# A change to a kernel

A Trainium2 kernel in raw Bass. Each change is traced through the code before it is run; then its result is given, and at the end why.

## The inputs

From the reference program:

~~~python
D_MODEL = 2048
BATCH = 1
SEQ = 256
DEPTH = 1
N_MEM = 256
D_MIX = D_MODEL
D_DELTA = D_MIX // 2
D_CONV = D_MIX - D_DELTA
DN_HEADS = 8
DN_HEAD_DIM = D_DELTA // DN_HEADS
DN_CONV_W = 4
DN_CHUNK = 64
CF_CONV_W = 31
XA_HEADS = 4
XA_HEAD_DIM = D_MODEL // XA_HEADS
D_FF = 4 * D_MODEL
EPS = 1e-6
D_IN = 4 * D_DELTA + 2 * DN_HEADS + 2 * D_CONV
GRID_W = 64
CTX_LEN = 256
MLA_HEADS = 8
MLA_NOPE = 128
MLA_ROPE = 64
MLA_V = 128
MLA_Q_RANK = 512
MLA_KV_RANK = 512
MLA_SCALE = (MLA_NOPE + MLA_ROPE) ** -0.5
ROPE_BASE = 10000.0
NA_HEADS = 4
NA_HEAD_DIM = 128
NA_KH = 8
NA_KW = 16
NA_SCALE = NA_HEAD_DIM ** -0.5
FN_GROUPS = 4
FN_CH = 128
MLA_WIDTH = MLA_HEADS * MLA_V
NA_WIDTH = NA_HEADS * NA_HEAD_DIM
FN_WIDTH = FN_GROUPS * FN_CH
MIX_WIDTH = MLA_WIDTH + NA_WIDTH + FN_WIDTH
IN_SPLITS = (MLA_Q_RANK, MLA_KV_RANK, MLA_ROPE, NA_WIDTH, NA_WIDTH, NA_WIDTH, FN_WIDTH)
IN_COLS = sum(IN_SPLITS)
D_FF_2 = 5632
CONV_W = 3
Q_BLOCK = 128
_drawn_inputs = setup_inputs
def setup_inputs(seed=0):
    out = dict(first_inputs(seed))
    for name, value in second_inputs(seed + 1).items():
        if name != "x":
            out[name + "_2"] = value
    return out
def setup_inputs(seed=0):
    import zlib
    import numpy as np
    out = dict(_drawn_inputs(seed))
    spreads = {}
    factors = {'norm_mix_g': 3.246,
     'dn_norm_g': 6.69,
     'cf_dw_b': 3.19,
     'cf_ln_g': 5.701,
     'cf_ln_b': 6.518,
     'norm_xa_g': 8.0,
     'norm_mem_g': 8.0,
     'norm_mlp_g': 3.243,
     'g_attn_2': 8.0,
     'g_ffn_2': 4.246,
     'g_q_2': 8.0,
     'g_kv_2': 8.0,
     'na_rpb_2': 8.0,
     'conv_b_2': 4.895,
     'g_final_2': 2.783}
    for name, (base, spread) in spreads.items():
        noise = np.random.default_rng([zlib.crc32(name.encode()), seed]).standard_normal(out[name].shape)
        drawn = base * np.exp(spread * noise) if base else spread * noise
        out[name] = __import__('jax').numpy.asarray(drawn.astype(out[name].dtype))
    for name, factor in factors.items():
        out[name] = (out[name] * factor).astype(out[name].dtype)
    return out
~~~

## The kernel

This version passes the check below. Parts that the changes do not touch are left out, as marked.

~~~python
import numpy as np
from contextlib import ExitStack
import concourse.bass as bass
from concourse import mybir
from concourse.alu_op_type import AluOpType as ALU
F32 = mybir.dt.float32
F32R = mybir.dt.float32r
ACT = mybir.ActivationFunctionType
AX = mybir.AxisListType
ds = bass.ds
P = 128
D = 2048
T = 256
DC = D // P
# ... lines 15 to 17 left out
DN_H, DN_TAPS, CF_TAPS = 8, 4, 31
XA_H = 4
# ... lines 20 to 23 left out
LC = LAT // P
# ... lines 25 to 30 left out
SLOT = 1024
RAW_N, SPL_N, MOD_N = 8, 4, 2
NCOL = 256
LAG = 3
class Phase:
    def __init__(self, name, nblocks, chunks, per_body=2, per_slot=4, ncol=NCOL, flip=False, mod=0):
        self.name, self.nblocks, self.chunks, self.flip, self.mod = name, nblocks, chunks, flip, mod
        self.K, self.per_slot, self.ncol = per_body, per_slot, ncol
        self.iters = nblocks // per_body
        self.slots_per_block = -(-chunks // per_slot)
        self.S = self.slots_per_block * per_body
        self.slots = self.slots_per_block * nblocks
FF1_ROUNDS = 4
# ... lines 44 to 50 stand in the diff
    ]
    for r in range(FF1_ROUNDS):
        out += [Phase(f"w1_{r}", 8, DC, mod=1), Phase(f"w2_{r}", 8, DC, mod=1)]
    for who in ("c", "x"):
        out += [Phase("ckv_" + who, 2, DC), Phase("nak_" + who, 2, DC), Phase("nav_" + who, 2, DC, flip=True)]
        if who == "x":
            out += [Phase("cq", 2, DC), Phase("naq", 2, DC), Phase("fn", 2, DC)]
        out += [Phase("kr_" + who, 1, DC, per_body=1, per_slot=8, ncol=P)]
    for who in ("c", "x"):
        out += [Phase("kn_" + who, 4, LC, per_body=4), Phase("v_" + who, 4, LC, per_body=4, flip=True)]
    out += [Phase("qn", 4, LC, per_body=4), Phase("qr", 2, LC, per_body=2)]
    out += [Phase("wout2", 8, DC)]
    for r, n in enumerate(FF2_ROUNDS):
        out += [Phase(f"up_{r}", n, DC, per_body=2 if n % 2 == 0 else 1)]
        out += [Phase(f"down_{r}", 8, n, per_body=2 if n == 16 else 8)]
    slot = block = mod = 0
    mod_block = {1: MOD_CTX, 2: 0}
    for ph in out:
        ph.slot0, ph.block0 = slot, block
        ph.mod0 = mod
        if ph.mod:
            ph.mod_block0 = mod_block[ph.mod]
            mod_block[ph.mod] += ph.iters
# ... lines 74 to 82 left out
PH, N_SLOTS = phases()
MOD_BLOCKS = [ph.mod_block0 + i for ph in PH.values() if ph.mod for i in range(ph.iters)]
def columns(parts):
    at, out = 0, {}
# ... lines 87 to 102 left out
def build(nc, x_t, mem_t, ctx_t, stream, mods, pvec, eye, cmix, catt, na_bias, na_mask, out_t):
    es = ExitStack()
    with es:
# ... lines 106 to 114 left out
        tmp = sb("tmp", [P, DC, T])
# ... lines 116 to 124 left out
        with ExitStack() as first:
            modraw = sb("modraw", [P, MOD_N, SLOT], stack=first)
            modacc = sb("modacc", [P, 4, NCOL], stack=first)
            with ExitStack() as mixer:
                qkvT = sb("qkvT", [P, 24, T], stack=mixer)
                zT = sb("zT", [P, 8, T], stack=mixer)
                cin = sb("cin", [P, 8, T + CF_TAPS - 1], stack=mixer)
# ... lines 132 to 134 left out
            with ExitStack() as mlp:
                hid = sb("hid", [P, 2, DC, T], F32R, stack=mlp)
        with ExitStack() as second:
            cq = sb("cq", [P, LC, T], stack=second)
# ... lines 139 to 163 left out
        bank = [es.enter_context(nc.psum_tensor(f"bank{i}", [P, 512], F32)) for i in range(8)]
        def b2(k):
            return bank[k][:, :].rearrange("p (a b) -> p a b", a=2)
        def b4(k):
            return bank[k][:, :].rearrange("p (a b) -> p a b", a=4)
        def par(name, k=0, n=1):
            return pv[:, PV[name][0] + k:PV[name][0] + k + n] if isinstance(k, int) else pv[:, ds(k + PV[name][0], n)]
# ... lines 171 to 179 left out
        block_free = sem("block_free")
        ev_a = sem("ev_a")
        ev_v = sem("ev_v")
        act_step = sem("act_step")
        dve_step = sem("dve_step")
# ... lines 185 to 193 left out
        act_ready = sem("act_ready")
        gate_pe, gate_act, gate_dve = sem("gate_pe"), sem("gate_act"), sem("gate_dve")
# ... lines 196 to 200 left out
        probs_t, probs_c, heads, head_hi = sem("probs_t"), sem("probs_c"), sem("heads"), sem("head_hi")
# ... lines 202 to 208 left out
        EV0 = 1
        EV_UP = 1
        FREE = 2
        class Counts:
            def __init__(self, eng):
                self.eng, self.base = eng, {}
            def at(self, s, n):
                v = n + self.base.get(s.name, 0)
                if not isinstance(v, int) or v > 0:
                    self.eng.wait_ge(s, v)
            def end(self, s, n):
                self.base[s.name] = self.base.get(s.name, 0) + n
        class Chain:
# ... lines 222 to 227 left out
            def tick(self, ins):
                ins.then_inc(self.s, 1)
                self.n += 1
            def now(self):
                return self.i * self.per + self.n
            def loop(self, i, per):
                self.n, self.i, self.per, self.mark = self.n - per, i, per, self.n
            def end(self, iters):
                assert self.n == self.mark, (self.n, self.mark)
                self.n, self.i, self.per = self.n + self.per * (iters - 1), 0, 0
        block = es.enter_context(nc.Block())
        def over(eng, ph, slot_of, evac_fn, chain, links, extra=None):
            ends = [(k + 1) * ph.slots_per_block - 1 + LAG for k in range(ph.K)]
# ... lines 241 to 243 left out
            def body(i, first, done):
                for j in range(ph.S):
                    if j >= done:
                        slot_fn(i, j)
                    if extra:
# ... lines 249 to 257 stand in the diff
                    chain.loop(i, links)
                    body(i, False, 0)
                chain.end(ph.iters)
            after = order[n + 1] if n + 1 < len(order) else None
            for j in range(LAG):
                if after and j < min(PRE, after.S):
# ... lines 264 to 270 stand in the diff
                sp.wait_ge(split_done, body * RAW_N + (j + 1))
                sp.dma_start(raw[:, j, :], stream[ds(body * RAW_N + j, 1), :, :].rearrange("a p n -> (a p) n")
                             ).then_inc(raw_in[j], 16)
            def load_mod(body, q):
                sp.wait_ge(mod_used, body * 4 + (q + 1))
                sp.dma_start(modraw[:, q % MOD_N, :], mods[ds(body * 4 + q, 1), :, :].rearrange("a p n -> (a p) n")
# ... lines 277 to 283 left out
            with_mod = PH["memk"].slot0 // RAW_N
# ... lines 285 to 290 left out
            sp.dma_start(out_t, tmp[:, :, :]).then_inc(stored, 16)
            sp.wait_ge(stored, 16)
        @block.gpsimd
        def _(pool):
            for dst, src in ((pv, pvec), (ident, eye[:, 0:P]), (ones, eye[:, P:2 * P]), (cz[:, 0:N_CM], cmix)):
                pool.dma_start(dst[:, :] if dst is not cz else dst, src).then_inc(params_in, 16)
# ... lines 297 to 301 left out
            pool.wait_ge(block_free, FREE + last.block0 + last.nblocks)
# ... lines 303 to 320 left out
            return b4(4 * hg + k)
        def attention_units(kind):
            return [(hd, mt) for hd in range({"cross": XA_H, "mla": MLA_H, "na": NA_H}[kind]) for mt in range(TT)]
        def key_tiles(kind):
            return TT if kind == "cross" else 2 * TT
# ... lines 326 to 332 stand in the diff
                        pe.wait_ge(block_free, i * ph.K + (ph.block0 + k + 1))
# ... lines 334 to 339 stand in the diff
                                for hf in range(ph.ncol // P if not ph.flip else TT):
                                    for n, (wx, ax) in enumerate(((whi, 0), (whi, 1), (wlo, 0))):
                                        if ph.flip:
                                            lhs = src[:, ax, c0 + kc, hf * P:(hf + 1) * P]
                                            rhs = wx[:, buf, ci * NCOL:(ci + 1) * NCOL]
                                        else:
                                            lhs = wx[:, buf, ci * ph.ncol + hf * P:ci * ph.ncol + (hf + 1) * P]
                                            rhs = src[:, ax, c0 + kc, :]
                                        mm = pe.matmul(b[:, hf * T:(hf + 1) * T], lhs, rhs,
                                                       start=(kc == 0 and hf == 0 and n == 0),
                                                       stop=(kc == ph.chunks - 1 and n == 2), skip_group_check=True)
                            mm.then_inc(slot_used, 1)
                            if ph.mod and j == 6:
                                mod_matmuls(ph, i)
                if ph.iters > 1:
                    with pe.Fori(0, ph.iters) as i:
                        body(i)
                else:
                    body(0)
            def mod_matmuls(ph, i):
                mb = i + ph.mod0
                pe.wait_ge(mod_used, mb * 4 + (4 + MOD_N))
                for w in range(ph.mod):
                    for hf in range(2):
                        for e in range(2):
                            mm = pe.matmul(bank[2][:, ds(i * 2 + (2 * ph.mod_block0 + 96 * w + hf), 1)], modacc[:, 2 * w + e, hf * P:(hf + 1) * P],
                                           ones[:, 0:1], start=(e == 0), stop=(e == 1), skip_group_check=True)
                mm.then_inc(mod_out, 1)
            def norm(chunks=DC):
                for q in range(chunks // 4):
                    c.at(squares, q + 1)
                    for k in range(4 * q, 4 * q + 4):
                        mm = pe.matmul(bank[3][:, 0:T], ones[:, :], tmp[:, k, :], start=(k == 0), stop=(k == chunks - 1))
                mm.then_inc(sums, 1)
                c.end(squares, chunks // 4)
# ... lines 375 to 380 stand in the diff
            norm()
            act_in(4)
            for mt in range(TT):
                for k in range(DC):
                    mm = pe.matmul(bank[3][:, 16 * mt:16 * mt + 16], tmp[:, k, mt * P:(mt + 1) * P],
                                   cc(CM, "w_ba")[:, 16 * k:16 * k + 16], start=(k == 0), stop=(k == DC - 1))
            mm.then_inc(gate_pe, 1)
            for name in ("glu", "qkv", "z"):
                phase(PH[name], act)
            def channel_sums(c0, s_, n):
                c.at(s_, n)
                for k in range(8):
                    mm = pe.matmul(bank[2][:, 0:T], ones[:, :], tmp[:, c0 + k, :], start=(k == 0), stop=(k == 7))
# ... lines 394 to 398 left out
            mm.then_inc(gate_pe, 1)
# ... lines 400 to 474 left out
                            mm = pe.matmul(bk(hg, 2)[:, n, :], KW[hg][:, n, :], VN[hg][:, n, :], start=True, stop=True)
                    mm.then_inc(dl_pe[hg], 1)
            for p in range(4):
                c.at(on_act, p // 2 + 1)
                pe.matmul(bank[4 + p][:, :], ones[:, :], tmp[:, 2 * p:2 * p + 2, :], start=True, stop=True).then_inc(on_pe, 1)
# ... lines 480 to 491 stand in the diff
                for u in range(len(units) + 2):
                    if u < len(units):
                        hd, mt = units[u]
                        tok = slice(mt * P, (mt + 1) * P)
                        b = bank[3 + u % 2]
                        if kind == "cross":
                            for k in range(XA_CH):
                                mm = pe.matmul(b[:, 0:T], tmp[:, XA_CH * hd + k, tok], memK[:, XA_CH * hd + k, :],
                                               start=(k == 0), stop=(k == XA_CH - 1))
                        elif kind == "na":
# ... lines 502 to 515 left out
                    if u >= 3 and u % 2 == 1:
                        hd = (u - 3) // 2
                        c.at(probs_c, u - 1)
                        if hd:
                            c.at(act_ready, hd)
                        pt = ev[:, :, :].rearrange("p a (b t) -> p (a b) t", b=2)
                        for cd in range(XA_CH if kind == "cross" else 1):
                            b = bank[cd // 2 if kind == "cross" else 0]
                            for k in range(kt):
                                if kind == "cross":
                                    val = memV[:, k, (XA_CH * hd + cd) * P:(XA_CH * hd + cd + 1) * P]
                                elif kind == "na":
                                    val = naV[:, k // 2, k % 2, hd * P:(hd + 1) * P]
                                else:
                                    val = mlaV[:, k // 2, k % 2, hd * P:(hd + 1) * P]
                                mm = pe.matmul(b[:, T * (cd % 2):T * (cd % 2) + T], val, pt[:, k, :],
                                               start=(k == 0), stop=(k == kt - 1))
                        mm.then_inc(heads, 1)
                c.end(probs, len(units))
# ... lines 535 to 557 stand in the diff
            act_in(NA_H)
            for g in range(FN_G):
                if g:
                    c.at(fn_act, 2 * g)
                for mt in range(TT):
# ... lines 563 to 571 left out
                if g:
                    c.at(act_ready, g)
                pe.matmul(bank[0][:, 0:T], cc(CA, "w_fnet")[:, g * P:(g + 1) * P], stat[:, 1, 0:T], start=True, stop=True).then_inc(heads, 1)
            act_in(FN_G)
            norm(LC)
            act_in(1)
# ... lines 578 to 580 left out
            act_in(1)
# ... lines 582 to 584 left out
            act_in(1)
# ... lines 586 to 588 left out
            for n in range(1 + MLA_H // 2):
                src = kr[:, 0, :] if n == 0 else qR[:, n - 1, :]
                pe.matmul(bank[3 + n][:, 0:T], cc(CA, "swap"), src, start=True, stop=True).then_inc(rope_pe, 1)
            c.at(rope_dve, 1 + MLA_H // 2)
            attention("mla")
# ... lines 594 to 606 stand in the diff
            c = Counts(sc)
            chain = Chain(sc, act_step)
            def slot(ph):
                def f(i, j):
                    at = ph.slot0 + j
                    sc.wait_ge(raw_in[at % RAW_N], i * (16 * (ph.S // RAW_N)) + 16 * (at // RAW_N + 1))
                    sc.wait_ge(slot_used, i * ph.S + (at + 1))
                    sc.activation(whi[:, at % SPL_N, :], raw[:, at % RAW_N, :], ACT.Copy).then_inc(hi_done, 1)
                return f
            def done(ph, n):
# ... lines 617 to 623 stand in the diff
                    return f
# ... lines 625 to 639 stand in the diff
                        ins = sc.activation(ev[:, 0, hf * T:(hf + 1) * T], b2(b)[:, hf, :], ACT.Copy,
                                            scale=par("dn_conv", n * 8 + (4 * hf + 3)))
                    ins.then_inc(ev_a, 1)
                    sc.wait_ge(block_free, n + (FREE + ph.block0 + 1))
# ... lines 644 to 656 stand in the diff
                    sc.wait_ge(block_free, n + (FREE + ph.block0 + 1))
                    chain(sc.activation(ev[:, 1, :], ev[:, 0, :], ACT.Square))
                    sc.activation(hid[:, 0, ds(n * 2, 2), :], ev[:, 1, :].rearrange("p (a b) -> p a b", a=2),
                                  ACT.Copy).then_inc(ev_a, 1)
# ... lines 661 to 667 stand in the diff
                            ins = sc.activation(ev[:, 0, hf * T:(hf + 1) * T], b2(b)[:, hf, :], ACT.Identity,
                                                scale=par("ff_conv", n * 6 + (6 * first + 3 * hf + 1)),
                                                bias=par("ff_b", n * 2 + (2 * first + hf)))
                        ins.then_inc(ev_a, 1)
                        sc.wait_ge(block_free, n + (FREE + ph.block0 + 1))
                        sc.activation(ev[:, 1, 0:T], ev[:, 0, 0:T], ACT.Silu).then_inc(ev_a, 1)
                    return f
                return make
            def phase(name, evac, links=0):
                over(sc, PH[name], slot, evac(PH[name]), chain, links)
            def before(name):
                sc.wait_ge(block_free, FREE + PH[name].block0)
            def norm(src, chunks=DC, c0=0, shift=None, split=True, at=0):
                for q in range(chunks // 4):
                    sc.activation(tmp[:, 4 * q:4 * q + 4, :], src[:, 4 * q:4 * q + 4, :], ACT.Square).then_inc(squares, 1)
                c.at(var, 1)
                sc.activation(stat[:, 0, T:2 * T], stat[:, 0, 0:T], ACT.Sqrt).then_inc(std, 1)
                c.end(var, 1)
                if split:
                    for q in range(chunks // 4):
                        c.at(normed, q + 1)
                        if shift is None:
                            ins = sc.activation(act[:, 0, c0 + 4 * q:c0 + 4 * q + 4, :], tmp[:, 4 * q:4 * q + 4, :], ACT.Copy)
                        else:
                            for k in range(4 * q, 4 * q + 4):
                                ins = sc.activation(act[:, 0, k, :], tmp[:, k, :], ACT.Identity, bias=modt[:, shift + k:shift + k + 1])
                        ins.then_inc(norm_hi, 1)
                    c.end(normed, chunks // 4)
            sc.wait_ge(params_in, 64)
            sc.activation(small[:, C_SILU:C_SILU + 2 * DC], pv[:, PV["c"][0]:PV["c_ctx"][1]], ACT.Silu).then_inc(mod_ready, 1)
# ... lines 698 to 704 stand in the diff
            c.at(gate_dve, 1)
            sc.activation(row(BETA).rearrange("p (a b) -> p a b", a=2),
                          bank[3][:, 0:32].rearrange("p (a b) -> p a b", a=2)[:, :, 0:8], ACT.Sigmoid)
            sc.activation(gt[:, EA, 0:8], par("a_log", 0, 8), ACT.Exp)
            chain(sc.activation(row(LN1), row(A1), ACT.Abs))
            chain(sc.activation(row(LN1), row(LN1), ACT.Exp, scale=-1.0))
# ... lines 711 to 713 left out
            sc.wait_ge(act_step, chain.n)
            square(0)
            square(1)
            c.at(gate_pe, 2)
# ... lines 718 to 722 left out
            sc.activation(tmp[:, 8:16, :], tmp[:, 0:8, :], ACT.Square).then_inc(cf_act, 1)
# ... lines 724 to 731 left out
            for q in range(2):
# ... lines 733 to 736 left out
                sc.activation(act[:, 0, 8 + 4 * q:12 + 4 * q, :], tmp[:, 8 + 4 * q:12 + 4 * q, :], ACT.Copy).then_inc(cf_act, 1)
# ... lines 738 to 782 left out
            for q in range(2):
                sc.activation(tmp[:, 4 * q:4 * q + 4, :], qkvT[:, 16 + 4 * q:20 + 4 * q, :], ACT.Square).then_inc(on_act, 1)
# ... lines 785 to 885 left out
            sc.wait_ge(block_free, FREE + PH["down_2"].block0 + PH["down_2"].nblocks)
            norm(h, split=False)
        @block.vector
        def _(ve):
            c = Counts(ve)
            chain = Chain(ve, dve_step)
            ve.memset(cin[:, :, 0:CF_TAPS - 1], 0.0).then_inc(split_done, RAW_N)
            ve.memset(small[:, 120:121], 0.0).then_inc(slot_used, SPL_N)
            ve.memset(small[:, 122:123], 0.0).then_inc(block_free, FREE)
            ve.memset(small[:, 123:124], 0.0).then_inc(ev_v, EV0)
            mod_mark = {}
            def mod_chunk(ph, i, k):
# ... lines 898 to 903 left out
                if k >= 2:
                    if (k - 2) % 4 == 3:
                        ve.wait_ge(mod_used, mb * 4 + ((k - 2) // 4 + 1 + MOD_N))
                    else:
                        ve.wait_ge(dve_step, mod_mark[k - 2])
                for w in range(ph.mod):
                    wt = modraw[:, q % MOD_N, (k % 4) * NCOL:(k % 4 + 1) * NCOL]
                    col = small[:, C_SILU + DC * w + k:C_SILU + DC * w + k + 1]
                    acc = modacc[:, 2 * w + k % 2, :]
                    if k < 2:
                        ins = ve.tensor_scalar(acc, wt, col, None, ALU.mult)
                    else:
                        ins = ve.scalar_tensor_tensor(acc, wt, col, acc, ALU.mult, ALU.add)
                if k % 4 == 3:
                    ins.then_inc(mod_used, 1)
                else:
                    chain.tick(ins)
                    mod_mark[k] = chain.now()
            def slot(ph):
                def f(i, j):
                    at = ph.slot0 + j
                    ks = MOD_AT[j] if ph.mod and j < len(MOD_AT) else ()
                    for k in ks[:1]:
                        mod_chunk(ph, i, k)
                    ve.wait_ge(hi_done, i * ph.S + (at + 1))
                    ve.tensor_tensor(wlo[:, at % SPL_N, :], raw[:, at % RAW_N, :], whi[:, at % SPL_N, :].bitcast(F32),
                                     ALU.subtract).then_inc(split_done, 1)
                    for k in ks[1:]:
                        mod_chunk(ph, i, k)
                return f
# ... lines 934 to 947 stand in the diff
                            else:
                                ins.then_inc(dve_step, 1)
                                chain.n += 1
                        if j < DN_TAPS - 1:
# ... lines 952 to 965 stand in the diff
                        else:
                            for hf in range(2):
                                o = h[:, ds(n * 2 + hf, 1), :]
                                ins = ve.scalar_tensor_tensor(o, b2(b)[:, hf:hf + 1, :], modt[:, ds(n * 2 + (gate + hf), 1)], o,
                                                              ALU.mult, ALU.add)
                            ins.then_inc(block_free, 1)
# ... lines 972 to 978 stand in the diff
                                     ALU.subtract).then_inc(ev_v, 1)
# ... lines 980 to 986 stand in the diff
                                o = ev[:, 0, hf * T + do.start:hf * T + do.stop]
                                ins = ve.scalar_tensor_tensor(o, b2(b)[:, hf, so], par("ff_conv", n * 6 + (6 * first + 3 * hf + j)), o,
                                                              ALU.mult, ALU.add)
                                if j == 2 and hf:
                                    ins.then_inc(block_free, 1)
                                else:
                                    ins.then_inc(dve_step, 1)
                                    chain.n += 1
                            if j == 0:
                                ve.wait_ge(dve_step, chain.i * chain.per + chain.n)
                        c.at(ev_a, n * 2 + 2)
                        chain(ve.tensor_tensor(ev[:, 1, T:2 * T], ev[:, 1, 0:T], ev[:, 0, T:2 * T], ALU.mult))
                        t = ev[:, 1:2, T:2 * T]
                        chain(ve.tensor_copy(hid[:, 0, ds(n, 1), :], t))
                        ve.tensor_tensor(hid[:, 1, ds(n, 1), :], t, hid[:, 0, ds(n, 1), :].bitcast(F32), ALU.subtract).then_inc(ev_v, 1)
                    return f
                return make
            def phase(name, evac, links=0, extra=None):
                ph = PH[name]
                over(ve, ph, slot, evac(ph), chain, links + (12 if ph.mod else 0), extra)
            def norm(src, gain, chunks=DC, c0=0, shift=None, into=None):
                c.at(sums, 1)
                ve.tensor_scalar(stat[:, 0, 0:T], bank[3][:, 0:T], 1.0 / (chunks * P), EPS, ALU.mult, ALU.add).then_inc(var, 1)
# ... lines 1010 to 1014 left out
                def lower(q):
                    c.at(norm_hi, q + 1)
                    if shift is None:
                        ks = slice(4 * q, 4 * q + 4)
                        ins = ve.tensor_tensor(act[:, 1, c0 + 4 * q:c0 + 4 * q + 4, :], tmp[:, ks, :],
                                               act[:, 0, c0 + 4 * q:c0 + 4 * q + 4, :].bitcast(F32), ALU.subtract)
                    else:
                        for k in range(4 * q, 4 * q + 4):
                            ins = ve.scalar_tensor_tensor(act[:, 1, k, :], tmp[:, k, :], modt[:, shift + k:shift + k + 1],
                                                          act[:, 0, k, :].bitcast(F32), ALU.add, ALU.subtract)
                    ins.then_inc(act_ready, 1)
                for q in range(chunks // 4):
                    for k in range(4 * q, 4 * q + 4):
                        ins = ve.scalar_tensor_tensor(dst[:, k, :], src[:, k, :], gain(k), stat[:, 1, 0:T], ALU.mult, ALU.mult)
# ... lines 1029 to 1032 left out
                if into is None:
                    lower(chunks // 4 - 1)
                    c.end(norm_hi, chunks // 4)
                return ins
            def g(name):
                return lambda k: par(name, k)
            ve.wait_ge(params_in, 64)
# ... lines 1040 to 1063 stand in the diff
            ins.then_inc(gate_dve, 1)
            c.at(gate_act, 1)
            chain(ve.scalar_tensor_tensor(gt[:, GC, :], gt[:, A1, :], 0.0, gt[:, LN1, :], ALU.max, ALU.add))
            for mt in range(TT):
                r = slice(8 * mt, 8 * mt + 8)
                ins = ve.scalar_tensor_tensor(gt[:, G, r], gt[:, GC, r], -1.0, gt[:, EA, 0:8], ALU.mult, ALU.mult)
            ins.then_inc(gate_dve, 1)
            c.at(cf_pe, 1)
            ve.tensor_scalar(stat[:, 0, 0:T], bank[2][:, 0:T], 1.0 / D_CONV, None, ALU.mult).then_inc(cf_dve, 1)
            c.at(cf_dve, 2)
            ve.tensor_tensor(tmp[:, 0:8, :], tmp[:, 0:8, :], stat[:, 0:1, 0:T].to_broadcast([P, 8, T]), ALU.subtract).then_inc(cf_dve, 1)
            c.at(cf_dve, 3)
            for p in range(9):
                if p < 8:
                    c.at(l2_pe, p + 1)
                    ve.tensor_scalar(stat[:, p % 2, :], bank[4 + p % 4][:, :], 1.0, EPS, ALU.mult, ALU.add).then_inc(l2_dve, 1)
                if p:
                    q = p - 1
                    c.at(l2_act, q + 1)
                    chain(ve.reciprocal(stat[:, q % 2, :], stat[:, q % 2, :]))
                    o = qkvT[:, 2 * q:2 * q + 2, :]
                    chain(ve.scalar_tensor_tensor(o, o, float(P) ** -0.5 if q < 4 else 1.0,
                                                  stat[:, q % 2, :].rearrange("p (a b) -> p a b", a=2), ALU.mult, ALU.mult))
# ... lines 1087 to 1089 left out
            ve.tensor_scalar(stat[:, 0, 0:T], bank[2][:, 0:T], 1.0 / D_CONV, EPS, ALU.mult, ALU.add).then_inc(cf_dve, 1)
            c.at(cf_act, 2)
            chain(ve.reciprocal(stat[:, 1, 0:T], stat[:, 0, T:2 * T]))
            for q in range(2):
                for k in range(4 * q, 4 * q + 4):
                    ins = ve.scalar_tensor_tensor(tmp[:, k, :], tmp[:, k, :], par("ln_g", k), stat[:, 1, 0:T], ALU.mult, ALU.mult)
                ins.then_inc(cf_dve, 1)
            for q in range(2):
                c.at(cf_act, 3 + q)
                ve.tensor_tensor(act[:, 1, 8 + 4 * q:12 + 4 * q, :], tmp[:, 8 + 4 * q:12 + 4 * q, :],
                                 act[:, 0, 8 + 4 * q:12 + 4 * q, :].bitcast(F32), ALU.subtract).then_inc(act_ready, 1)
# ... lines 1101 to 1104 left out
            for ch in CHUNKS:
# ... lines 1106 to 1112 left out
                for hg in GROUPS:
# ... lines 1114 to 1117 left out
                    ve.tensor_tensor(DT[hg], bk(hg, 0), every(cc(CM, "below")), ALU.add).then_inc(dl_dve[hg], 1)
# ... lines 1119 to 1123 left out
                    ve.tensor_tensor(KBT[hg], qkvT[:, 8 + 4 * hg:12 + 4 * hg, tok], bk(hg, 1), ALU.mult).then_inc(dl_dve[hg], 1)
                for hg in GROUPS:
# ... lines 1126 to 1134 left out
                    ve.tensor_tensor(ATT[hg], bk(hg, 1), DT[hg], ALU.mult).then_inc(dl_dve[hg], 1)
                    mine(hg, "aat")
                def masked(hg, lv):
                    ve.tensor_tensor(MT[hg], AT[hg], every(cc(CM, "levels")[:, lv * P:(lv + 1) * P]), ALU.mult).then_inc(dl_dve[hg], 1)
# ... lines 1139 to 1156 left out
            for p in range(4):
                c.at(on_pe, p + 1)
                ve.tensor_scalar(stat[:, p % 2, :], bank[4 + p][:, :], 1.0 / P, EPS, ALU.mult, ALU.add).then_inc(on_dve, 1)
# ... lines 1160 to 1163 left out
                ve.tensor_tensor(o, o, zT[:, 2 * p:2 * p + 2, :], ALU.mult).then_inc(on_dve, 1)
                c.at(on_act, 2 + 2 * p + 2)
                ve.tensor_tensor(act[:, 1, 2 * p:2 * p + 2, :], o, act[:, 0, 2 * p:2 * p + 2, :].bitcast(F32),
                                 ALU.subtract).then_inc(act_ready, 1)
# ... lines 1168 to 1175 left out
            def attention(kind, c0=0):
# ... lines 1177 to 1179 left out
                for u in range(len(units) + 2):
                    if u < len(units):
# ... lines 1182 to 1188 left out
                        src = b[:, 0:nk]
                        if kind == "na":
                            ve.scalar_tensor_tensor(pb[:, 0:T], b[:, 0:T], NA_SCALE, bias[:, hd, mt, :], ALU.mult, ALU.add)
                            chain(ve.tensor_scalar(pb[:, T:2 * T], b[:, T:2 * T], NA_SCALE, None, ALU.mult))
                            src = pb
                        chain(ve.tensor_reduce(small[:, m:m + 1], src, AX.X, ALU.max))
                        ve.tensor_scalar(small[:, m + 1:m + 2], small[:, m:m + 1], -scale, None, ALU.mult).then_inc(maxes, 1)
                        c.at(exps, u + 1)
                        chain(ve.reciprocal(small[:, m + 3:m + 4], small[:, m + 2:m + 3]))
                        ve.tensor_scalar(pb, pb, small[:, m + 3:m + 4], None, ALU.mult).then_inc(probs, 1)
                    if u >= 3 and u % 2 == 1:
                        hd = (u - 3) // 2
                        c.at(head_hi, hd + 1)
                        if kind == "cross":
                            for k in range(2):
                                ks = slice(XA_CH * hd + 2 * k, XA_CH * hd + 2 * k + 2)
                                ins = ve.tensor_tensor(act[:, 1, ks, :], b2(k), act[:, 0, ks, :].bitcast(F32), ALU.subtract)
                        else:
                            ins = ve.tensor_tensor(act[:, 1, c0 + hd, :], bank[0][:, 0:T], act[:, 0, c0 + hd, :].bitcast(F32),
                                                   ALU.subtract)
                        ins.then_inc(act_ready, 1)
# ... lines 1210 to 1237 left out
            for gg in range(FN_G):
                c.at(head_hi, gg + 1)
                ve.tensor_tensor(act[:, 1, 12 + gg, :], bank[0][:, 0:T], act[:, 0, 12 + gg, :].bitcast(F32), ALU.subtract).then_inc(act_ready, 1)
# ... lines 1241 to 1250 left out
            ve.wait_ge(block_free, FREE + PH["qr"].block0 + PH["qr"].nblocks)
            for n in range(1 + MLA_H // 2):
                x_ = kr[:, 0, :] if n == 0 else qR[:, n - 1, :]
# ... lines 1254 to 1258 left out
                ve.tensor_tensor(x_, stat[:, 0, 0:T], stat[:, 1, 0:T], ALU.add).then_inc(rope_dve, 1)
# ... lines 1260 to 1268 left out
            norm(h, g("g_final"), into=tmp).then_inc(out_ready, 1)
def slots_of(w, ph, cols=None):
# ... lines 1271 to 1300 left out
    at = {}
    o = 0
    for name, n in (("cq", LAT), ("ckv", LAT), ("kr", ROPE), ("naq", 512), ("nak", 512), ("nav", 512), ("fn", 512)):
        at[name] = (o, o + n)
# ... lines 1305 to 1326 left out
    for name, ph in PH.items():
# ... lines 1328 to 1388 left out
~~~

## The check

Each version is built for the chip and then run in the instruction-level simulator with its race detector on. The run must end, and the outputs must be finite and agree with the reference within bounds. A version can fail by a data race, a semaphore race, a deadlock, NaN or inf, wrong values, a read of memory that it has not written, or a refusal by the build. The simulator fills memory that was never written with NaN and refuses most reads of bytes that still belong to an earlier tile. The race detector takes semaphore waits and drains, with what follows from them, as order. Queue order serves between TensorE's matmuls and transposes, except in the row-tile case below; on another engine it does not order a compute instruction's write after an earlier compute instruction's read, whatever the distance. It also counts as data races, when nothing orders them, two engines on one PSUM bank and 32-partition quadrant, reads included; two matmuls from different row tiles of one tiling mode into one bank and quadrant; and two Pool instructions in which different Q7 cores both read or both write the same 16 partitions, the cores being counted from each operand's start partition. A wait on an engine's compute instruction covers its earlier compute instructions. Most reads of SBUF or PSUM bytes last written under another tensor's name are refused, padding included.

## Change 1, to the kernel above

~~~diff
--- before.py
+++ after.py
@@ -44,7 +44,7 @@
 FF2_ROUNDS = (16, 16, 12)
 def phases():
     out = [
-        Phase("glu", 8, DC), Phase("qkv", 12, DC), Phase("z", 4, DC),
+        Phase("glu", 8, DC), Phase("qkv", 12, DC, per_body=4), Phase("z", 4, DC),
         Phase("wout", 8, DC),
         Phase("memk", 8, DC, mod=2), Phase("memv", 8, DC, flip=True, mod=2),
         Phase("wq", 8, DC, mod=2), Phase("wo", 8, DC, mod=2),
@@ -249,9 +249,9 @@
                         extra(i, j)
                     for k, t in enumerate(ends):
                         if t == j:
-                            evac_fn(i * ph.K + k, (ph.block0 + k) % 2)
+                            evac_fn(i * ph.K + k, (ph.block0 + k) % 2, k)
                         elif t - ph.S == j and not first:
-                            evac_fn((i - 1) * ph.K + k, (ph.block0 + k) % 2)
+                            evac_fn((i - 1) * ph.K + k, (ph.block0 + k) % 2, k)
             body(0, True, min(PRE, ph.S) if n else 0)
             if ph.iters > 1:
                 with eng.Fori(1, ph.iters) as i:
@@ -264,7 +264,7 @@
                     slot_of(after)(0, j)
                 for k, t in enumerate(ends):
                     if t - ph.S == j:
-                        evac_fn((ph.iters - 1) * ph.K + k, (ph.block0 + k) % 2)
+                        evac_fn((ph.iters - 1) * ph.K + k, (ph.block0 + k) % 2, k)
         @block.sync
         def _(sp):
             def load(body, j):
@@ -326,7 +326,7 @@
         @block.tensor
         def _(pe):
             c = Counts(pe)
-            def phase(ph, src, c0=0):
+            def phase(ph, src, c0=0, after=None):
                 def body(i):
                     for k in range(ph.K):
                         b = bank[(ph.block0 + k) % 2]
@@ -334,6 +334,8 @@
                         for sl in range(ph.slots_per_block):
                             j = k * ph.slots_per_block + sl
                             pe.wait_ge(split_done, i * ph.S + (ph.slot0 + j + 1 + RAW_N))
+                            if after and k == 0:
+                                c.at(after[0], after[1] + (sl + 1) * after[2])
                             buf = (ph.slot0 + j) % SPL_N
                             for ci in range(ph.per_slot):
                                 kc = sl * ph.per_slot + ci
@@ -375,6 +377,9 @@
             def act_in(n):
                 c.at(act_ready, n)
                 c.end(act_ready, n)
+            def phase_in(name):
+                phase(PH[name], act, after=(act_ready, 0, 1))
+                c.end(act_ready, DC // 4)
             def phase_out(ph):
                 pe.wait_ge(block_free, FREE + ph.block0 + ph.nblocks)
             pe.wait_ge(params_in, 64)
@@ -480,12 +485,10 @@
             act_in(2 + 4)
             phase(PH["wout"], act)
             norm()
-            act_in(4)
-            phase(PH["memk"], act)
+            phase_in("memk")
             phase(PH["memv"], act)
             norm()
-            act_in(4)
-            phase(PH["wq"], act)
+            phase_in("wq")
             def attention(kind):
                 units = attention_units(kind)
                 kt = key_tiles(kind)
@@ -535,23 +538,23 @@
                 c.end(probs_c, len(units))
             phase_out(PH["wq"])
             attention("cross")
-            act_in(XA_H)
-            phase(PH["wo"], act)
+            phase_in("wo")
             norm()
-            act_in(4)
             for r in range(FF1_ROUNDS):
-                phase(PH[f"w1_{r}"], act)
-                c.at(ev_v, PH[f"w1_{r}"].nblocks * (r + 1) + EV0)
-                phase(PH[f"w2_{r}"], hid)
+                if r:
+                    phase(PH[f"w1_{r}"], act)
+                else:
+                    phase_in("w1_0")
+                phase(PH[f"w2_{r}"], hid, after=(ev_v, PH[f"w1_{r}"].nblocks * r + EV0, 2))
             c.end(ev_v, PH["w1_0"].nblocks * FF1_ROUNDS)
             norm()
             norm()
-            act_in(4)
-            for name in ("ckv_c", "nak_c", "nav_c", "kr_c"):
+            phase_in("ckv_c")
+            for name in ("nak_c", "nav_c", "kr_c"):
                 phase(PH[name], act)
             norm()
-            act_in(4)
-            for name in ("ckv_x", "nak_x", "nav_x", "cq", "naq", "fn", "kr_x"):
+            phase_in("ckv_x")
+            for name in ("nak_x", "nav_x", "cq", "naq", "fn", "kr_x"):
                 phase(PH[name], act)
             phase_out(PH["kr_x"])
             attention("na")
@@ -594,13 +597,14 @@
             act_in(MLA_H)
             phase(PH["wout2"], act)
             norm()
-            act_in(4)
             done = 0
             for r, n in enumerate(FF2_ROUNDS):
-                phase(PH[f"up_{r}"], act)
+                if r:
+                    phase(PH[f"up_{r}"], act)
+                else:
+                    phase_in("up_0")
+                phase(PH[f"down_{r}"], hid, after=(ev_v, EV_UP * done + EV0, 4 * EV_UP))
                 done += n
-                c.at(ev_v, EV_UP * done + EV0)
-                phase(PH[f"down_{r}"], hid)
             norm()
         @block.scalar
         def _(sc):
@@ -617,7 +621,7 @@
                 sc.wait_ge(slot_used, n * ph.slots_per_block + (ph.slot0 + ph.slots_per_block + SPL_N))
             def to(dst, flip=False, func=ACT.Copy):
                 def make(ph):
-                    def f(n, b):
+                    def f(n, b, k):
                         done(ph, n)
                         o = dst[:, 0:TT, ds(n * NCOL, NCOL)] if flip else dst[:, ds(n * 2, 2), :]
                         sc.activation(o, b2(b), func).then_inc(block_free, 1)
@@ -625,15 +629,15 @@
                 return make
             def one(dst):
                 def make(ph):
-                    def f(n, b):
+                    def f(n, b, k):
                         done(ph, n)
                         sc.activation(dst, bank[b][:, 0:T], ACT.Copy).then_inc(block_free, 1)
                     return f
                 return make
             def nothing(ph):
-                return lambda n, b: None
+                return lambda n, b, k: None
             def conv4(ph):
-                def f(n, b):
+                def f(n, b, k):
                     done(ph, n)
                     sc.wait_ge(block_free, n + (FREE + ph.block0))
                     for hf in range(2):
@@ -644,13 +648,13 @@
                     chain(sc.activation(qkvT[:, ds(n * 2, 2), :], ev[:, 0, :].rearrange("p (a b) -> p a b", a=2), ACT.Silu))
                 return f
             def glu(ph):
-                def f(n, b):
+                def f(n, b, k):
                     done(ph, n)
                     sc.wait_ge(block_free, n + (FREE + ph.block0))
                     sc.activation(ev[:, 0, 0:T], b2(b)[:, 1, :], ACT.Sigmoid).then_inc(ev_a, 1)
                 return f
             def relu2(ph):
-                def f(n, b):
+                def f(n, b, k):
                     done(ph, n)
                     c.at(ev_v, n + EV0)
                     sc.activation(ev[:, 0, :], bank[b][:, :], ACT.Relu).then_inc(block_free, 1)
@@ -661,7 +665,7 @@
                 return f
             def gated(first):
                 def make(ph):
-                    def f(n, b):
+                    def f(n, b, k):
                         done(ph, n)
                         c.at(ev_v, n * EV_UP + EV0)
                         for hf in range(2):
@@ -698,7 +702,7 @@
             sc.wait_ge(src_in, 16)
             norm(h)
             phase("glu", glu)
-            phase("qkv", conv4, 2)
+            phase("qkv", conv4, PH["qkv"].K)
             phase("z", to(zT, func=ACT.Silu))
             def row(r):
                 return gt[:, r, :]
@@ -934,14 +938,14 @@
             def done(ph, n):
                 ve.wait_ge(slot_used, n * ph.slots_per_block + (ph.slot0 + ph.slots_per_block + SPL_N))
             def nothing(ph):
-                return lambda n, b: None
+                return lambda n, b, k: None
             def conv4(ph):
-                def f(n, b):
+                def f(n, b, k):
                     c.at(ev_a, n + 1)
                     for j in range(1, DN_TAPS):
                         for hf in range(2):
                             o = ev[:, 0, hf * T + j:(hf + 1) * T]
-                            ins = ve.scalar_tensor_tensor(o, b2(b)[:, hf, 0:T - j], par("dn_conv", n * 8 + (4 * hf + 3 - j)), o,
+                            ins = ve.scalar_tensor_tensor(o, b2(b)[:, hf, 0:T - j], conv4_w[:, 8 * k + 4 * hf + 3 - j:8 * k + 4 * hf + 4 - j], o,
                                                           ALU.mult, ALU.add)
                             if j == DN_TAPS - 1 and hf:
                                 ins.then_inc(block_free, 1)
@@ -952,14 +956,14 @@
                             ve.wait_ge(dve_step, chain.i * chain.per + chain.n)
                 return f
             def glu(ph):
-                def f(n, b):
+                def f(n, b, k):
                     c.at(ev_a, n + 1)
                     ve.tensor_tensor(cin[:, ds(n, 1), CF_TAPS - 1:CF_TAPS - 1 + T], b2(b)[:, 0:1, :],
                                      ev[:, 0, 0:T].rearrange("p (a b) -> p a b", a=1), ALU.mult).then_inc(block_free, 1)
                 return f
             def resid(gate=None):
                 def make(ph):
-                    def f(n, b):
+                    def f(n, b, k):
                         done(ph, n)
                         if gate is None:
                             ve.tensor_tensor(h[:, ds(n * 2, 2), :], b2(b), h[:, ds(n * 2, 2), :], ALU.add).then_inc(block_free, 1)
@@ -972,7 +976,7 @@
                     return f
                 return make
             def relu2(ph):
-                def f(n, b):
+                def f(n, b, k):
                     c.at(ev_a, n + 1)
                     o = hid[:, 0, ds(n * 2, 2), :]
                     ve.tensor_tensor(hid[:, 1, ds(n * 2, 2), :], ev[:, 1, :].rearrange("p (a b) -> p a b", a=2), o.bitcast(F32),
@@ -980,7 +984,7 @@
                 return f
             def gated(first):
                 def make(ph):
-                    def f(n, b):
+                    def f(n, b, k):
                         c.at(ev_a, n * 2 + 1)
                         for j, so, do in ((0, slice(0, T - 1), slice(1, T)), (2, slice(1, T), slice(0, T - 1))):
                             for hf in range(2):
@@ -1040,24 +1044,46 @@
             ve.wait_ge(mod_ready, 1)
             ve.wait_ge(src_in, 16)
             norm(h, g("norm_mix"))
-            phase("glu", glu)
+            conv_x, conv_w, conv4_w = modraw[:, 0, 0:T + CF_TAPS - 1], modraw[:, 1, 0:CF_TAPS + 1], modraw[:, 1, 64:64 + 8 * 4]
+            conv_mark = {}
+            def conv31(ph, i0, stage=False):
+                def f(i, j):
+                    if stage and j == LAG:
+                        chain(ve.tensor_copy(conv4_w, par("dn_conv", i * 8 * ph.K, 8 * ph.K)))
+                    chunk = i + i0
+                    if isinstance(chunk, int) and chunk < 0:
+                        if j == ph.S - 1:
+                            c.at(gate_pe, 1)
+                        return
+                    if j == 0:
+                        ve.wait_ge(block_free, chunk + (FREE + 1))
+                        ve.tensor_copy(conv_x.rearrange("p (a b) -> p a b", a=1), cin[:, ds(chunk, 1), :])
+                        ve.tensor_copy(conv_w[:, 0:CF_TAPS], par("cf_conv", chunk * CF_TAPS, CF_TAPS))
+                        chain(ve.tensor_copy(conv_w[:, CF_TAPS:], par("cf_b", chunk)))
+                    for t in range(j * CF_TAPS // ph.S, (j + 1) * CF_TAPS // ph.S):
+                        acc, x_, w = modacc[:, t % 2, :], conv_x[:, t:t + T], conv_w[:, t:t + 1]
+                        if t >= 2:
+                            ve.wait_ge(dve_step, conv_mark[t - 2])
+                        if t == 0:
+                            ins = ve.tensor_scalar(acc, x_, w, conv_w[:, CF_TAPS:], ALU.mult, ALU.add)
+                        elif t == 1:
+                            ins = ve.tensor_scalar(acc, x_, w, None, ALU.mult)
+                        else:
+                            ins = ve.scalar_tensor_tensor(acc, x_, w, acc, ALU.mult, ALU.add)
+                        chain.tick(ins)
+                        conv_mark[t] = chain.now()
+                    if j == ph.S - 1:
+                        ve.wait_ge(dve_step, conv_mark[CF_TAPS - 1])
+                        chain(ve.tensor_tensor(tmp[:, ds(chunk, 1), :], modacc[:, 0:1, :], modacc[:, 1:2, :], ALU.add))
+                return f
+            CONV_LINKS = 1 + CF_TAPS + 1
+            before_qkv = PH["glu"].iters - 1
+            phase("glu", glu, CONV_LINKS, conv31(PH["glu"], -1))
             c.end(ev_a, 8)
-            c.at(gate_pe, 1)
-            def conv31(i0):
-                def f(i, j):
-                    o = tmp[:, ds(i + i0, 1), :]
-                    for t in range(4 * j, min(4 * j + 4, CF_TAPS)):
-                        x_ = cin[:, ds(i + i0, 1), t:t + T]
-                        w = par("cf_conv", i * CF_TAPS + (CF_TAPS * i0 + t))
-                        if t == 0:
-                            chain(ve.tensor_scalar(o, x_, w, par("cf_b", i + i0), ALU.mult, ALU.add))
-                        else:
-                            chain(ve.scalar_tensor_tensor(o, x_, w, o, ALU.mult, ALU.add))
-                return f
-            phase("qkv", conv4, 2 * 5 + CF_TAPS, conv31(0))
+            phase("qkv", conv4, PH["qkv"].K * 5 + 1 + CONV_LINKS, conv31(PH["qkv"], before_qkv, stage=True))
             c.end(ev_a, 12)
-            phase("z", nothing, CF_TAPS, conv31(PH["qkv"].iters))
-            assert PH["qkv"].iters + PH["z"].iters == 8
+            phase("z", nothing, CONV_LINKS, conv31(PH["z"], before_qkv + PH["qkv"].iters))
+            assert before_qkv + PH["qkv"].iters + PH["z"].iters == 8
             ve.memset(small[:, 125:126], 0.0).then_inc(cf_dve, 1)
             for mt in range(TT):
                 ins = ve.tensor_tensor(gt[:, A1, 8 * mt:8 * mt + 8], bank[3][:, 16 * mt + 8:16 * mt + 16], par("dt", 0, 8), ALU.add)
~~~

### Trace

1. The hunks, in order.
- `qkv` gets `per_body=4`: K=4, iters=3, S=16.
- `over`: passes the static `k` to `evac_fn`.
- TensorE `phase`: optional `after` wait per slot when `k == 0`. `phase_in` replaces `act_in(4)` or `act_in(XA_H)` before `memk`, `wq`, `wo`, `w1_0`, `ckv_c`, `ckv_x`, `up_0`. The `ev_v` waits move into `w2_r` and `down_r`.
- ScalarE evacuations: new signature; `qkv` links become `PH["qkv"].K`.
- VectorE `conv4`: weights come from `conv4_w`.
- VectorE `conv31`: rewritten with `conv_x`, `conv_w`, `conv4_w` (views of `modraw`), accumulators `modacc[:, 0:2, :]`, result to `tmp[:, chunk]`. It starts in `glu`; the `gate_pe` wait moves into it.

2. `phase_in` counts. Slot `sl` holds chunks 4sl..4sl+3 and waits `act_ready >= base + sl + 1`. `lower(q)` increments once after writing `act[:, 1, 4q:4q+4]`, behind `norm_hi >= q+1`, so the hi half is covered too. For `wo`, head `hd` writes chunks `XA_CH*hd..`, and XA_CH is 2048/4/128 = 4, so slot `sl` matches head `sl`. `c.end(act_ready, DC // 4)` adds 4, equal to the old 4 and XA_H. Blocks with k > 0 follow block 0's four waits on the TensorE queue.

3. `w2_r`: slot `sl` waits `ev_v >= 8r + 1 + 2(sl+1)`. Block n of `w1` writes `hid` chunks 2n, 2n+1 and increments once, so chunks 0..3 need 2 blocks. At sl=3 the value is 8(r+1)+1, the old wait. `down_r`: one chunk per block, `done + 1 + 4(sl+1)`. For r=2: done=32, three slots, last value 45, equal to the old 44+1. Could an early wait starve on a lagged evacuation? The last `w1` block is evacuated in the tail `for j in range(LAG)`, which needs `slot_used` of `w1` and no matmul of `w2`. Closed.

4. Link counts. ScalarE `conv4` has one chain per block, so 4. VectorE `conv4` has 3 taps × 2 halves − 1 = 5 ticks per block, so 20, plus 1 staging tick, plus CONV_LINKS = 1+31+1 = 33. The taps `j*31//S` up to `(j+1)*31//S` cover 0..30 for S=8 and S=16. Chunks: `glu` i=1..3 gives 0..2, `qkv` 3..5, `z` 6..7; 3+3+2 = 8.

5. `conv4_w` timing in `qkv`. `ends` = 6, 10, 14, 18. Block k=3 is evacuated at j = 18−16 = 2 of the next trip, with the previous trip's columns 24..31. Staging happens at j = LAG = 3, after that, and before k=0 at j=6. The index `8k + 4hf + 3 − j` into a copy from `i*32` equals the old `n*8 + 4hf + 3 − j`. Columns 64..95 do not overlap `conv_w` (0..31).

6. Is the staging copy ordered after the reads of `conv4_w`? The last `conv4` instruction of block n = 4(i−1)+3 reads column 28 and increments `block_free`, not `dve_step`. The following `extra(i, 3)` issues the copy first. In `over`, `extra` precedes the evacuation, so at j=2 the evacuation is the last thing issued. The VectorE slot function at j=3 waits `hi_done` of slot `at` (count at+1). ScalarE runs `slot_fn(i, 3)` after its own j=2 evacuation, which contains `sc.wait_ge(block_free, n + (FREE + ph.block0 + 1))`, met by exactly that VectorE instruction. The order follows through `hi_done`. Closed.

7. `modacc` in the taps. Tap t waits `conv_mark[t-2]`, the last writer of the same accumulator. The final add waits `conv_mark[30]`, which covers tap 29. The body of `Chain.__call__` is left out; its use (`chain(ve.reciprocal(...))` followed by a reader) marks it as tick and wait. The j=0 chain then orders both earlier copies before tap 0, and the final add orders all taps before the next trip's copies into `conv_x`, `conv_w`. `modacc[:, t % 2, :]` is 256 wide, equal to T. `conv_x` is 286 of 1024.

8. `cin` read. `ve.wait_ge(block_free, chunk + FREE + 1)` with `glu` block0 = 0 is met by the `glu` evacuation of block `chunk`. In trip i, j=0, blocks 0..2i−2 are evacuated; chunk i−1 is 0, 1, 2 against 0, 2, 4. No deadlock. The padding memset is earlier on the engine and covered by that wait.

9. `tmp` and `gate_pe`. Trip 0 has the integer chunk −1 and waits `gate_pe >= 1` at j=7, with no ticks. TensorE increments it after the `w_ba` matmuls that read `tmp`, before `glu`. The first write `tmp[:, 0]` comes in trip 1. ScalarE's reads of `tmp` in `norm` are covered by `norm_hi`. Closed.

10. `modraw` now has a further writer, `conv31`. The sync engine's `load_mod` does `sp.wait_ge(mod_used, body * 4 + (q + 1))` and writes `modraw[:, q % MOD_N, :]`. `mod_used` starts from a pre-increment of MOD_N, as `mb * 4 + (4 + MOD_N)` shows; the line that makes it is not printed. The first two loads are therefore gated by that pre-increment and by their place in the sync queue. `with_mod = PH["memk"].slot0 // RAW_N` gives that place: slots 32+48+16+32 = 128, body 16. The loop lines 277–290 are left out.

11. Order against the last `conv31` reads. The load of body b, slot j waits `split_done >= 8b + j + 1`; with the pre-increment of 8 this is the split of slot 8(b−1)+j. In body 16, or even body 13, the sync queue has waited on splits of slot 96 or later. `z` covers slots 80..95. The final taps at j=7 of trip 1 come after the split of slot 95. The split of slot 96 is issued in the tail of `over`, later on VectorE, and a wait on it covers earlier instructions. A load placed by `with_mod` has seen splits near slot 120, far past that. The DMAs rewrite whole `modraw` slots under the same name, and `mod_chunk` with `k < 2` overwrites `modacc` with `tensor_scalar`.

12. Names and space. `modraw` and `modacc` are allocated in `first`, before `mixer`, so they do not alias `qkvT`, `zT` or `cin`. No new allocation. Every view is written under its own tensor name before its first read. Scalars are `[P, 1]` fp32 SBUF operands, two of one dtype in tap 0.

13. Slot arithmetic with S=16: `16 * (ph.S // RAW_N)` is 32 per trip; `at % 8` and `at % 4` stay fixed per trip, and `(block0 + k) % 2` alternates since K is even. Block and slot totals are unchanged. The stream packing in `slots_of` is not printed; slot order by block does not depend on K in the printed `Phase`.

14. Weighing. The counts agree with the old constants and each new write has a wait that covers it. The riskiest accesses are the staging copy into `conv4_w`, closed through ScalarE's `block_free` wait and `hi_done`, and the first `load_mod` into `modraw`, closed by the `split_done` wait in `load` at body `with_mod`. The forecast is a pass.

Verdict before the run: it passes the check (chance of passing: 77 in 100).

### Result

The version failed with a data race.

~~~text
PsumBankConflict: PSUM bank conflict (core 0): Activation READ(bank0) and the earlier PE WRITE(bank0) both use PSUM bank 0, partitions 0-31, and nothing orders them: the earlier instruction is PE instruction #6161 and engine Activation is only synchronized with PE instructions through #6142.
Prior Instruction I-3161 :  PE Matmult out=[dt.float32@bank0_set:[[512, 128], [1, 256]]] in=[dt.float32r@act_set+768:[[8192, 128], [1, 256]], dt.float32r@whi_set+768:[[4096, 128], [1, 128]]] start_tensor_calc=False stop_tensor_calc=False tile_size=(128, 128) tile_position=(0, 0) 
Current Instruction I-11671 : ACT Activation wait:S[heads]>=4 out=[dt.float32r@act_set+3072:[[8192, 128], [1, 512]]] in=[dt.float32@bank0_set:[[512, 128], [1, 512]], 0, 1, 0] func=ActivationFunctionType.Copy 
~~~

## Trying a fix

ScalarE reads 512 columns of `bank0` into `act` from element 3072, chunk 12, behind `heads` >= 4: the high half of head 3 of the cross attention. The earlier TensorE write, #6161, multiplies `act` chunk 3 by `whi` into `bank0`: block 0, slot 0 of `wo`. ScalarE knows TensorE only through #6142. Step 2 matched slots to heads in `act` but left out the banks. Every cross head leaves its result in `bank[0]` and `bank[1]`; `phase_in("wo")` lets slot 0 start at the first `act_ready`, with head 3 still being evacuated. `block_free` counts no attention reads. A repair can hold the first `wo` matmul for the fourth `act_ready`, which VectorE gives after both halves are read. The other `phase_in` calls follow `norm()`, which uses `bank[3]`, so they can stay.

~~~diff
--- before.py
+++ after.py
@@ -539,5 +539,6 @@
             phase_out(PH["wq"])
             attention("cross")
-            phase_in("wo")
+            act_in(XA_H)
+            phase(PH["wo"], act)
             norm()
             for r in range(FF1_ROUNDS):
~~~

`act_in(XA_H)` puts every read of `bank[0]` and `bank[1]` by the heads before the first `wo` matmul, and still advances the `act_ready` base by 4, so later counts stand. The wait is the one of the passing kernel, so no deadlock is added. The remaining risk lies behind this point: the early starts of `w2_r`, `down_r`, `ckv_c`, `ckv_x` and `up_0`. Their counts agree, and `block_free` guards their banks, so a pass is likely. Chance of passing: 88 in 100.

The patched version passed the check.

The run confirms that the full wait before `wo` closes the fault; the patched version was not run on a chip. The patch cures it and adds no order beyond the kernel before the change. It gives up the early start of `wo` on its first heads. The other `phase_in` calls, the `ev_v` waits per slot and the new `conv31` stay; they passed together, and none was tested alone. The early start of `w1_0` also belongs in the list of remaining risks given before the run.

## Why change 1 failed

The rule comes from the check: two engines on one PSUM bank and quadrant need an order, reads included. The Trainium skill, "PSUM — Partial Sum Buffer", states that such an overlap raises a collision error and corrupts reads. Head 3's result can also be overwritten before it is read, so the results could be wrong on a chip too (not run).

`wo` has block0 = 8+12+4+8+8+8+8 = 56, so its first block is in bank 0. TensorE had already passed base + 3 at `c.at(act_ready, hd)`, so the new `act_ready` waits of slots 0 to 2 were met before `wo` began. The `block_free` wait (57) was met by `phase_out` (58).

Before the change `act_in(XA_H)` waited for base + 4. VectorE raises it after its own read of `b2(k)`, behind `c.at(head_hi, hd + 1)`. The line that raises `head_hi` is not printed, but the same VectorE instruction reads the `act[:, 0, ks, :]` that the ScalarE copy writes, so the copy is ordered before `wo`.

The trace in hindsight. Step 2 went wrong: "For `wo`, head `hd` writes chunks `XA_CH*hd..` … so slot `sl` matches head `sl`." The numbers are right, but the step treated `act_ready` only as "`act` is written". It never asked what else the removed `act_in(XA_H)` ordered.

The printed code showed it. VectorE's `tensor_tensor(act[:, 1, ks, :], b2(k), ...)` reads banks 0 and 1 before `ins.then_inc(act_ready, 1)`, and `b = bank[(ph.block0 + k) % 2]` gives the bank of the first `wo` block.

Step 1 listed no PSUM bank for this hunk. Step 14's "each new write has a wait that covers it" was false for the first matmuls of `wo`. The patched version keeps the waits counted in step 3 and passed.

To carry over. When one wait for a full count before a matmul phase is split into per-slot waits, check, for each matmul that can now run earlier, whether an increment that it no longer waits for also freed a PSUM bank that it writes. Compute that bank, and find the wait that orders the write after the bank's last reader.
